# A change to a kernel

A Trainium2 kernel in raw Bass. Each change is traced through the code before it is run; then its result is given, and at the end why.

## The inputs

From the reference program:

~~~python
D_MODEL = 1024
BATCH = 1
SEQ = 1024
DEPTH = 1
HEAD_DIM = 64
Q_BLOCK = 128
EPS = 1e-6
A_HEADS = 8
A_W = A_HEADS * HEAD_DIM
B_HEADS = 8
B_W = B_HEADS * HEAD_DIM
B_Q_RANK = 256
B_KV_RANK = 128
IDX_HEADS = 8
IDX_DIM = 32
IDX_TOPK_MAX = 256
C_GROUPS = ((128, 1), (512, 4), (2048, 16))
C_HEADS_PER_GROUP = 4
C_HEADS = C_HEADS_PER_GROUP * len(C_GROUPS)
C_W = C_HEADS * HEAD_DIM
IN_WIDTHS = (A_W, A_W, A_W, A_HEADS, A_W,
             B_Q_RANK, B_KV_RANK, IDX_DIM, IDX_HEADS, B_W,
             C_W, C_W, C_W, C_W,
             D_MODEL, D_MODEL, D_MODEL)
D_IN = sum(IN_WIDTHS)
kernel_name = "hybrid_fox_dsa_dilated_gated"
F32 = jnp.float32
_drawn_inputs = setup_inputs
def setup_inputs(seed: int = 0) -> dict:
    key = jax.random.key(seed)
    ks = jax.random.split(key, 16)
    nrm = lambda k, shape, fan_in: jax.random.normal(k, shape, F32) * (fan_in ** -0.5)
    return {
        "x": jax.random.normal(ks[0], (BATCH, SEQ, D_MODEL), F32),
        "norm_g": 1.0 + 0.05 * jax.random.normal(ks[1], (DEPTH, D_MODEL), F32),
        "w_in": nrm(ks[2], (DEPTH, D_MODEL, D_IN), D_MODEL),
        "b_forget": 1.0 + 0.5 * jax.random.normal(ks[3], (DEPTH, A_HEADS), F32),
        "g_cq": 1.0 + 0.05 * jax.random.normal(ks[4], (DEPTH, B_Q_RANK), F32),
        "w_uq": nrm(ks[5], (DEPTH, B_Q_RANK, B_W), B_Q_RANK),
        "w_uq_idx": nrm(ks[6], (DEPTH, B_Q_RANK, IDX_HEADS * IDX_DIM), B_Q_RANK),
        "g_ckv": 1.0 + 0.05 * jax.random.normal(ks[7], (DEPTH, B_KV_RANK), F32),
        "w_ukv": nrm(ks[8], (DEPTH, B_KV_RANK, 2 * HEAD_DIM), B_KV_RANK),
        "w_a": nrm(ks[9], (DEPTH, A_W, D_MODEL), A_W),
        "w_b": nrm(ks[10], (DEPTH, B_W, D_MODEL), B_W),
        "w_c": nrm(ks[11], (DEPTH, C_W, D_MODEL), C_W),
        "w_o": nrm(ks[12], (DEPTH, D_MODEL, D_MODEL), D_MODEL),
        "final_g": 1.0 + 0.05 * jax.random.normal(ks[13], (D_MODEL,), F32),
    }
def setup_inputs(seed=0):
    import zlib
    import numpy as np
    out = dict(_drawn_inputs(seed))
    spreads = {}
    factors = {'g_ckv': 6.884}
    for name, (base, spread) in spreads.items():
        noise = np.random.default_rng([zlib.crc32(name.encode()), seed]).standard_normal(out[name].shape)
        drawn = base * np.exp(spread * noise) if base else spread * noise
        out[name] = __import__('jax').numpy.asarray(drawn.astype(out[name].dtype))
    for name, factor in factors.items():
        out[name] = (out[name] * factor).astype(out[name].dtype)
    return out
~~~

## The kernel

This version passes the check below. Parts that the changes do not touch are left out, as marked.

~~~python
from contextlib import ExitStack
import numpy as np
import concourse.bass as bass
from concourse import mybir
P = 128
D = 1024
T = 1024
KC = D // P
TB = T // P
HALF = 512
HD = 64
A_HEADS, B_HEADS, C_HEADS, IDX_HEADS = 8, 8, 12, 8
# ... lines 13 to 23 left out
COL, at = {}, 0
# ... lines 25 to 30 left out
ACTF = mybir.ActivationFunctionType
# ... lines 32 to 34 left out
RATE_B = 0.84
# ... lines 36 to 38 left out
SHARES = 3
PW = 432
NCH = {"a": 4, "b": 4, "c": 6}
def c_slope(h):
    return float(np.float32(2.0 ** (-8.0 * (h + 1) / C_HEADS)))
def build_plan():
    plan, uses, blocks = [], [0] * 4, []
    count = {"ring": 0, "tp": 0, "hs": 0, "S": 0, "L": 0, "unit": 0, "z": 0, "zt": 0, "qk": 0}
    tiles, unit_of_tp, units_seen, last_split = {}, [], [], {}
# ... lines 48 to 50 left out
    def ring():
        count["ring"] += 1
        return use(2 + count["ring"] % 2)
    def nxt(name, n=1):
        count[name] += n
        return count[name] - n
    def step(kind, **kw):
        plan.append((kind, kw))
        return kw
# ... lines 60 to 77 left out
    def tile_pieces(kind, c, src, chunks=KC, parts=1, **kw):
        u = [use(0), use(1)]
        tiles[kind, c] = u
# ... lines 81 to 95 left out
        for base in range(0, chunks, 4):
            nk = min(4, chunks - base)
            last = base + nk == chunks
# ... lines 99 to 116 left out
    def pump(pieces):
        waiting = len(soon)
        owed[0] += pieces
        while owed[0] >= 1 and fill:
            owed[0] -= 1
            flush_later()
            try:
                next(fill[0])
            except StopIteration:
                fill.pop(0)
                owed[0] += 1
                continue
            while waiting and soon:
                waiting -= 1
                soon.pop(0)()
        while waiting and soon:
            waiting -= 1
            soon.pop(0)()
        if not fill:
            owed[0] = 0.0
    def flush():
        while fill:
            pump(1)
        flush_later()
        flush_soon()
    picking = [("bit", n) for n in range(32)] + [("bound", 0), ("above", 0), ("above", 1), ("count", 0), ("equal", 0), ("equal", 1)]
    picking += [(kind, i) for i in range(2, TB) for kind in ("ties", "mask")]
    def pick():
# ... lines 145 to 188 stand in the diff
                step("q_split", ch=x["ch"], half=1)
            if s < n and x["br"] == "b" and x["ch"] + 1 < NCH["b"] and x["b"] == 6:
                step("q_split", ch=x["ch"] + 1, half=0)
            if x["br"] == "b" and s == 0:
                next(fill[0])
                owed[0] = 0.5
            elif x["br"] != "b" and s >= n:
                pump(1 if s == n else 0)
# ... lines 197 to 209 stand in the diff
                    flush()
                    fill.extend(qkv(br, ch + 1) if ch + 1 < NCH[br] else after())
            def v_turns(ch=ch):
# ... lines 213 to 219 stand in the diff
                for h in range(2 * ch, 2 * ch + 2) if ch else ():
# ... lines 221 to 228 stand in the diff
        for half in range(2):
            step("share_turn", br=br, half=half, use=ring())
    def merge(br):
        n = NCH[br]
        early = EARLY if br == "a" else 0
        for c in range(early, n):
            for piece, _ in enumerate(tile_pieces("z" + br, c, "h", br=br)):
# ... lines 236 to 255 left out
    def turn_back(half, parts, free=None):
# ... lines 257 to 294 left out
    for parts in ((0, 1), (2, 3)):
# ... lines 296 to 358 left out
    step("phase", name="a")
    attend("a", lambda: [tile_pieces("ea", c, "h") for c in range(EARLY)] + [merge("a")])
    step("phase", name="b")
# ... lines 362 to 368 stand in the diff
    fill.append(merge("b"))
    flush()
    step("phase", name="o")
    first_wo = len(blocks)
    for half in range(2):
        for cc in range(KC):
            blocks.append(dict(kind="wo", nk=4, c=cc, half=half))
# ... lines 376 to 387 left out
    plan = ordered
    return plan, blocks, dict(unit_of_tp=unit_of_tp, units=units_seen, tiles=tiles, first_wo=first_wo)
def hybrid_layer_kernel(nc, x, norm_g, w_in, b_forget, g_cq, w_uq, w_uq_idx, g_ckv, w_ukv, w_a, w_b, w_c, w_o, final_g,
                        out):
    plan, blocks, info = build_plan()
    tiles, units = info["tiles"], info["units"]
    with ExitStack() as ctx:
        def sb(name, shape, dt=F32, es=ctx):
# ... lines 396 to 401 left out
        def at(kib, name, shape, dt=F32):
            with ExitStack() as es:
                if kib:
                    sb(name + "_below", [P, int(kib * 256)], F32, es)
                return sb(name, shape, dt, es)
# ... lines 407 to 422 left out
        Y = {"c": at(0, "yc", [P, 6, T]), "a": at(0, "ya", [P, 4, T]), "b": at(64, "yb", [P, 4, T])}
# ... lines 424 to 426 left out
        def by_turns(tiles, channels):
            return [tiles[ch % len(tiles)] for ch in range(channels)]
        k_c = [hi_lo(k, f"kc{k}") for k in (16, 88, 80)]
        Q = {"c": by_turns([hi_lo(k, f"qc{k}") for k in (24, 36)], NCH["c"]),
             "a": by_turns([hi_lo(k, f"qa{k}") for k in (80, 16)], NCH["a"])}
        K = {"c": [k_c[0], k_c[1], k_c[0], k_c[1], k_c[2],
                   (at(64, "kc_high", [P, T], F32R)[:], at(72, "kc_low", [P, T], F32R)[:])],
             "a": by_turns([hi_lo(k, f"ka{k}") for k in (88, 56)], NCH["a"])}
# ... lines 435 to 441 stand in the diff
        bits, cand, keep, pos, val, thr, over, above, carry, need = (state[:, i, :] for i in range(10))
        pos, val, thr, over, need = (t.bitcast(F32) for t in (pos, val, thr, over, need))
        bmc = at(62, "bmc", [P, 2, 2 * P])
        negc = [at(k, f"negc{k}", [P, T]) for k in (64, 48, 52)]
        khb, qb, srow = at(80, "khb", [P, 2, T], F32R), at(88, "qb", [P, 2, 2, HALF], F32R), at(76, "srow", [P, T])
        statT, natS = at(24, "statT", [8, 3, T]), at(36, "natS", [P, TB, 3, 2, 4])
# ... lines 448 to 464 left out
        share_b = sb("share_b", [P, SHARES, HALF])
        ident = sb("ident", [P, P])
        tri_b = sb("tri_b", [P, P], BF16)
# ... lines 468 to 475 left out
        top8 = sb("top8", [P, 8])
        nmax = sb("nmax", [P, 8])
        ssq = sb("ssq", [P, TB])
# ... lines 479 to 484 stand in the diff
        banks8 = [slot[0][:, 0:HALF], slot[0][:, HALF:T], slot[1][:, 0:HALF], slot[1][:, HALF:T],
                  bank[2][:], bank[3][:], bank[0][:], bank[1][:]]
        qb_dram = nc.dram_tensor("qb_scratch", [B_HEADS // 2, P, T], F32, kind="Internal").ap()
        kb_dram = nc.dram_tensor("kb_scratch", [P, 2, T], F32R, kind="Internal").ap()
        vb_dram = nc.dram_tensor("vb_scratch", [P, TB, HD], F32, kind="Internal").ap()
        share_dram = {br: nc.dram_tensor(f"share_scratch_{br}", [C_HEADS, T], F32, kind="Internal").ap() for br in "cab"}
        cum_dram = nc.dram_tensor("cum_scratch", [A_HEADS, T], F32, kind="Internal").ap()
# ... lines 492 to 498 left out
        bank_full = [sem(f"bank_full{i}") for i in range(4)]
        bank_free = [sem(f"bank_free{i}") for i in range(4)]
        slot_full, slot_free, logit_ready = sem("slot_full"), sem("slot_free"), sem("logit_ready")
# ... lines 502 to 511 left out
        cum_stored, negc_in = sem("cum_stored"), [sem(f"negc_in{i}") for i in range(4)]
# ... lines 513 to 518 left out
        bias_ready = sem("bias_ready")
# ... lines 520 to 529 left out
        def full(eng, u):
            eng.wait_ge(bank_full[u[0]], u[1] + 1)
        def freed(eng, u):
            eng.wait_ge(bank_free[u[0]], u[1] + 1)
        def claim(pe, u):
            if u[1]:
                pe.wait_ge(bank_free[u[0]], u[1])
# ... lines 537 to 545 left out
        def block_done(eng, n):
            if blocks[n]["last"]:
                full(eng, blocks[n]["done"])
            else:
                eng.wait_ge(w_used, sum(not b["last"] for b in blocks[:n + 1]))
        loads, arrived = [], [0] * RAW
        for n, b in enumerate(blocks):
            rows = slice(b.get("base", 0) * P, (b.get("base", 0) + b["nk"]) * P)
            kind, c = b["kind"], b["c"]
            def cols(w, col, width=P):
# ... lines 556 to 584 left out
        def logit_bias(u, hh):
            if u["br"] == "a":
                return negc[(2 * u["ch"] + hh) % 4][:, 0:u["W"]]
            if u["br"] == "b":
                return score_of(u["b"])
            return bmc[:, hh, 0:P] if u["ch"] // 2 == 2 else bmc[:, hh, 2 * P - u["W"]:2 * P]
        def stats_of(u, hh):
# ... lines 592 to 603 stand in the diff
        for kind, a in plan:
            steps.setdefault(kind, []).append(a)
        last_low = {"w" + br: max(z["hs"] for z in steps["z_split"] if z["br"] == br) + 1 for br in "cab"}
        mix_base = {"a": 0, "b": 2 * KC}
        b_low = max(r["hs"] for r in steps["back"] if r["part"] < 3) + 1
        last_S, last_pv, last_logit = {}, {}, {}
# ... lines 610 to 616 stand in the diff
        stat_uses = [a["use"] for a in steps["stat_turn"]]
        def turned_room(eng, grp):
            if grp["tp"] >= PTS:
                full(eng, info["unit_of_tp"][grp["tp"] - PTS]["pv"])
# ... lines 621 to 634 left out
        def _(sp):
# ... lines 636 to 641 left out
            for j in range(4):
                for at_col, name, width in ((0, "cq", 384), (384, "kidx", 40), (424, "fa", 8)):
                    w = w_in[0, 2 * j * P:(2 * j + 2) * P, COL[name]:COL[name] + width].rearrange("(k p) c -> p k c", p=P)
                    sp.dma_start(pw_raw[:, 2 * j:2 * j + 2, at_col:at_col + width], w).then_inc(nat_in[j], 16)
# ... lines 646 to 666 left out
        def _(pool):
            g = nc.gpsimd
            chain = [0]
            def then(ins):
                chain[0] += 1
                ins.then_inc(pool_consts, 1)
                pool.wait_ge(pool_consts, chain[0])
# ... lines 674 to 701 left out
            for kind, a in plan:
                if kind == "phase":
# ... lines 704 to 714 left out
                    if a["name"] == "c":
                        bias = b_forget[0].rearrange("(o h) -> o h", o=1).to_broadcast([P, A_HEADS])
# ... lines 717 to 813 left out
        def _(pe):
# ... lines 815 to 819 left out
            for kind, a in plan:
# ... lines 821 to 878 left out
                elif kind == "gate_sums":
                    pe.wait_ge(gates_ready, 1)
                    for half, u in enumerate(a["u"]):
# ... lines 882 to 884 left out
                        ins.then_inc(bank_full[u[0]], 1)
                elif kind == "b_k":
                    pe.wait_ge(pw_low, 3)
                    for th, u in enumerate(a["u"]):
                        claim(pe, u)
                        ts = slice(th * HALF, (th + 1) * HALF)
                        split_product(bank[u[0]][:], ukv_hl[:, 0, 0:2, :], ukv_hl[:, 1, 0:2, :], ckv_hl[:, 0, ts],
                                      ckv_hl[:, 1, ts], True, True).then_inc(bank_full[u[0]], 1)
                elif kind == "b_v":
# ... lines 894 to 899 left out
                    ins.then_inc(bank_full[u[0]], 1)
                elif kind in ("b_q", "i_q"):
# ... lines 902 to 906 left out
                    ts, cols = slice(th * HALF, (th + 1) * HALF), slice(a["c"] * P, (a["c"] + 1) * P)
# ... lines 908 to 910 left out
                    ins.then_inc(bank_full[u[0]], 1)
                elif kind == "i_dots":
# ... lines 913 to 915 left out
                    if a["S"] >= 2:
                        pe.wait_ge(slot_free, a["S"] - 1)
# ... lines 918 to 920 left out
                    for i in a["rows"]:
                        W = (i + 1) * P
                        for c0 in range(0, W, HALF):
                            c1 = min(W, c0 + HALF)
# ... lines 925 to 927 left out
                    ins.then_inc(slot_full, 1)
                elif kind == "v_turn":
# ... lines 930 to 936 left out
                    ins.then_inc(bank_full[a["use"][0]], 1)
                elif kind == "logits":
                    br, W = a["br"], a["W"]
                    if br != "b" and a["b"] == 0:
                        for w in "qk":
                            for u in tiles[w + br, a["ch"]]:
# ... lines 943 to 948 left out
                    if br == "b":
                        tq = slice(a["b"] % 4 * P, (a["b"] % 4 + 1) * P)
                        qt, kt, first = (qb[:, a["b"] // 4, 0, :], qb[:, a["b"] // 4, 1, :]), (khb[:, 0, :], khb[:, 1, :]), 0
# ... lines 952 to 981 stand in the diff
                        first = a["b"] // 2 * 2
# ... lines 983 to 994 stand in the diff
                        pe.wait_ge(slot_free, units_c[-1]["S"] + 1)
                    for j in range(4):
                        b = 4 * a["half"] + j
                        ins = pe.transpose(bank[a["use"][0]][0:8, j * P:(j + 1) * P],
                                           stat[:, a["g"], b].rearrange("p a h -> p (a h)"), ident[:])
                    ins.then_inc(bank_full[a["use"][0]], 1)
                elif kind == "stat_back":
# ... lines 1002 to 1008 left out
                    ins.then_inc(bank_full[a["use"][0]], 1)
                elif kind == "share_turn":
# ... lines 1011 to 1018 left out
                    ins.then_inc(bank_full[a["use"][0]], 1)
                elif kind == "final":
                    pe.wait_ge(slot_free, a["S"])
                    for half in range(2):
# ... lines 1023 to 1026 left out
                        for cc, tb in order:
# ... lines 1028 to 1030 left out
                            if half == 0 and cc == 0 and tb >= 4:
                                b = (2, 3, 0, 1)[tb - 4]
                                pe.wait_ge(bank_free[b], a["uses"][b])
# ... lines 1034 to 1044 left out
        def _(act):
# ... lines 1046 to 1048 left out
            def then(ins):
                chain[0] += 1
                ins.then_inc(act_chain, 1)
                act.wait_ge(act_chain, chain[0])
# ... lines 1053 to 1071 left out
            for kind, a in plan:
# ... lines 1073 to 1079 left out
                elif kind == "x_norm":
# ... lines 1081 to 1083 left out
                    first, last = a["blocks"]
# ... lines 1085 to 1137 left out
                elif kind == "gate_sums":
                    for half, u in enumerate(a["u"]):
                        full(act, u)
                        A(f_cum[:, half * HALF:(half + 1) * HALF], bank[u[0]][0:A_HEADS, :], ACTF.Copy,
                          scale=-1.0).then_inc(bank_free[u[0]], 1)
                elif kind == "b_k":
                    for th, u in enumerate(a["u"]):
                        full(act, u)
                        A(iq_hl[1][:, 0, th * HALF:(th + 1) * HALF], bank[u[0]][:], ACTF.Copy).then_inc(high_ready, 1)
                elif kind == "b_v":
                    u = a["u"][0]
                    full(act, u)
                    A(v_st[:].rearrange("p b d -> p (b d)"), bank[u[0]][:], ACTF.Copy).then_inc(bank_free[u[0]], 1)
                elif kind == "q_split":
                    ch, half = a["ch"], a["half"]
                    act.wait_ge(qb_in[half], 16 * (ch + 1))
                    A(qb[:, half, 0, :], qb[:, half, 1, :].bitcast(F32), ACTF.Copy).then_inc(q_high, 1)
                elif kind in ("b_q", "i_q"):
                    c, th, u = a["c"], a["th"], a["u"]
                    if kind == "b_q":
# ... lines 1158 to 1161 left out
                        dst, scale, done_sem = bq_raw[:], qs[:, c:c + 1], bank_free[u[0]]
                    else:
                        if c:
                            act.wait_ge(kv_spilled, 32)
                        dst, scale, done_sem = iq_hl[c][:, 0, :], 1.0, high_ready
                    full(act, u)
                    A(dst[:, th * HALF:(th + 1) * HALF], bank[u[0]][:], ACTF.Copy, scale=scale).then_inc(done_sem, 1)
                elif kind == "i_dots":
                    act.wait_ge(slot_full, a["S"] + 1)
                    if a["n"] >= RELUS:
                        act.wait_ge(relu_used, a["n"] - RELUS + 1)
                    W = sum((i + 1) * P for i in a["rows"])
                    A(relu_t[:, a["n"] % RELUS, 0:W], slot[a["S"] % 2][:, 0:W], ACTF.Relu).then_inc(slot_free, 1)
                elif kind in ("qc", "qa", "kc", "ka", "vc", "va"):
                    br, what, th = kind[1], kind[0], a["th"]
                    if what == "v" and a["c"] and th == 0:
                        full(act, tiles["V" + br, a["c"] - 1, 1])
                    elif kind == "vc" and th == 0:
                        act.wait_ge(kv_spilled, 32)
                    elif what != "v" and a["c"] >= 2 and th == 0:
                        act.wait_ge(slot_full, last_S[br, a["c"] - 2] + 1)
                    elif br == "a" and a["c"] == 0 and th == 0:
                        act.wait_ge(slot_full, last_S["c", NCH["c"] - (1 if what == "v" else 2)] + 1)
# ... lines 1185 to 1193 left out
                    if what == "v":
                        ins.then_inc(bank_free[th], 1)
                    else:
                        ins.then_inc(qk_high, 1)
                elif kind == "v_turn":
# ... lines 1199 to 1202 left out
                    A(V[br][a["ch"] % 2][:, 4 * a["half"]:4 * a["half"] + 4, :].rearrange("p b c -> p (b c)"), bank[a["use"][0]][:],
                      ACTF.Copy).then_inc(bank_free[a["use"][0]], 1)
                elif kind == "logits":
                    if a["br"] == "c" and a["b"] == 0:
                        g = a["ch"] // 2
                        if a["ch"]:
                            act.wait_ge(logit_ready, last_logit["c", a["ch"] - 1] + 1)
                        else:
                            act.wait_ge(pool_consts, 12)
                        m = band if g < 2 else pairs
                        for hh in range(2):
                            A(bmc[:, hh, 0:m.shape[1]], m, ACTF.Copy,
# ... lines 1215 to 1226 stand in the diff
                    u = a["unit"]
                    for grp in u["groups"][a["groups"]]:
                        b = grp["use"][0]
                        n = len(grp["parts"])
                        full(act, grp["use"])
                        turned_room(act, grp)
                        A(PT[u["br"]][:, grp["tp"] % PTS, 0:n, :].rearrange("p c q -> p (c q)"), bank[b][:, 0:n * P],
                          ACTF.Copy).then_inc(bank_free[b], 1)
# ... lines 1235 to 1241 stand in the diff
                    elif br == "c" and ch // 2 == 1:
# ... lines 1243 to 1249 stand in the diff
                        W = P * (j + 3)
                        A(idle_out[:, 0:W], score_of(j + 2), ACTF.Sign, bias=cand[:, j:j + 1].bitcast(F32), scale=-1.0,
                          accum_out=val[:, j:j + 1]).then_inc(act_counted, 1)
                        counted += 1
                        act.wait_ge(act_counted, counted)
                elif kind == "stat_turn":
                    if a["half"] == 0:
                        full(act, a["use"])
                        y, src = stat_rows(a)
                        A(y, src, ACTF.Copy).then_inc(bank_free[a["use"][0]], 1)
                elif kind == "stat_back":
                    full(act, a["use"])
                    A(natS[:].rearrange("p i g a h -> p (i g a h)"), bank[a["use"][0]][:, 0:TB * 24],
                      ACTF.Copy).then_inc(bank_free[a["use"][0]], 1)
                    act.wait_ge(share_diff, 1)
                    A(eS[:], eS[:], ACTF.Exp).then_inc(share_exp, 1)
                elif kind == "share_turn":
                    full(act, a["use"])
                    n = C_HEADS if a["br"] == "c" else A_HEADS
                    A(share_rows[a["br"]][0:n, a["half"] * HALF:(a["half"] + 1) * HALF], bank[a["use"][0]][0:n, :],
                      ACTF.Copy).then_inc(share_rows_full, 1)
                    act.wait_ge(share_rows_full, 2 * "cab".index(a["br"]) + a["half"] + 1)
                    act.sem_inc(bank_free[a["use"][0]], 1)
                elif kind == "z":
                    br, c, th = a["br"], a["c"], a["th"]
                    full(act, a["u"][th])
                    if a["held"] is not None:
                        act.wait_ge(low_ready, a["held"] + 1)
                    A(tm[:, 2 * th, :], bank[th][:], ACTF.Tanh, scale=0.5).then_inc(z_tanh, 1)
                elif kind == "z_early":
# ... lines 1280 to 1284 left out
                    A(tm_early[:, th, :], bank[th][:], ACTF.Tanh, scale=0.5).then_inc(z_tanh, 1)
                elif kind == "z_split":
                    th = a["th"]
                    act.wait_ge(z_mul, a["zn"] + 1)
                    A(YH[a["br"]][:, a["c"], th * HALF:(th + 1) * HALF], tm[:, 2 * th + 1, :], ACTF.Copy).then_inc(high_ready, 1)
                elif kind == "g":
# ... lines 1291 to 1298 left out
                    A(gate_of(br, c, th), bank[th][:], ACTF.Tanh, scale=0.5).then_inc(bank_free[th], 1)
                elif kind == "m_split":
# ... lines 1301 to 1304 left out
                    A(hs[:, 0, cc, :], mT[:, cc, :], ACTF.Copy, scale=0.25).then_inc(m_high, 1)
                elif kind == "final":
                    for cc in range(KC):
                        if cc >= KC - 2:
                            A(hs[:, 0, cc, :], mT[:, cc, :], ACTF.Copy, scale=0.25).then_inc(m_high, 1)
# ... lines 1310 to 1312 left out
                    for b in range(TB):
                        act.wait_ge(o_free, b + 1)
                        A(junk_o[:, 0:HALF], xo[b][:, 0:HALF], ACTF.Square, accum_out=top8[:, b:b + 1]).then_inc(o_ssq_first, 1)
                        act.wait_ge(res_ready, b + 1)
                        A(junk_o[:, HALF:D], xo[b][:, HALF:D], ACTF.Square, accum_out=ssq[:, b:b + 1]).then_inc(o_ssq, 1)
# ... lines 1318 to 1322 left out
        def _(dve):
# ... lines 1324 to 1326 left out
            def then(ins):
                chain[0] += 1
                ins.then_inc(dve_chain, 1)
                dve.wait_ge(dve_chain, chain[0])
# ... lines 1331 to 1343 left out
            def next_bit(n):
                if n == 0:
                    dve.wait_ge(pool_causal, PICKS)
                    for j in range(PICKS):
                        W = P * (j + 3)
# ... lines 1349 to 1362 left out
            def count(j, op):
                W = P * (j + 3)
# ... lines 1365 to 1373 left out
            for kind, a in plan:
# ... lines 1375 to 1382 left out
                elif kind == "x_norm":
# ... lines 1384 to 1387 left out
                    first, last = a["blocks"]
# ... lines 1389 to 1439 left out
                elif kind == "x_turn":
# ... lines 1441 to 1447 left out
                    ins.then_inc(bank_free[b], 1)
# ... lines 1449 to 1455 left out
                elif kind == "gates":
                    dve.wait_ge(bias_in, 16)
                    v.tensor_tensor(f_sum[:], fnat, f_bias[:, 0:1, :].to_broadcast([P, TB, A_HEADS]), ALU.add).then_inc(
# ... lines 1459 to 1462 left out
                elif kind == "gate_sums":
                    for u in a["u"]:
                        freed(dve, u)
                    v.tensor_tensor_scan(f_cum[:], f_cum[:], f_cum[:], 0.0, ALU.add, ALU.max).then_inc(cum_ready, 1)
                elif kind in ("qc", "kc", "qa", "ka"):
# ... lines 1468 to 1474 left out
                    v.scalar_tensor_tensor(to, src, SCALE if kind[0] == "q" else 1.0, was.bitcast(F32),
                                           ALU.mult, ALU.subtract).then_inc(bank_free[th], 1)
                elif kind == "b_k":
# ... lines 1478 to 1481 left out
                    for th, u in enumerate(a["u"]):
                        dve.wait_ge(low_ready, a["hs"] + th + 1)
                        dve.sem_inc(bank_free[u[0]], 1)
# ... lines 1485 to 1489 left out
                elif kind == "i_q":
# ... lines 1491 to 1495 left out
                    dve.sem_inc(bank_free[u[0]], 1)
                elif kind == "i_dots":
                    dve.wait_ge(slot_free, a["S"] + 1)
# ... lines 1499 to 1501 left out
                    for i in a["rows"]:
                        W, w = (i + 1) * P, wnat[:, i, a["h"]:a["h"] + 1]
# ... lines 1504 to 1506 left out
                        else:
                            ins = v.scalar_tensor_tensor(score_of(i), part, w, score_of(i), ALU.mult, ALU.add)
                        to += W
                    ins.then_inc(relu_used, 1)
                    if a["h"] == IDX_HEADS - 1:
# ... lines 1512 to 1530 stand in the diff
                    for j in range(PICKS):
                        if j not in BY_ACT:
                            then(count(j, ALU.is_lt))
                elif kind == "bound":
                    next_bit(32)
                    then(v.tensor_scalar(above, bits, 0xFFFF, None, ALU.bitwise_and))
                    then(v.tensor_scalar(above, above, 1.0, None, ALU.add))
# ... lines 1538 to 1560 left out
                elif kind == "ties":
                    i, j, W = a["n"], a["n"] - 2, P * (a["n"] + 1)
# ... lines 1563 to 1566 left out
                elif kind == "mask":
                    i, j, W = a["n"], a["n"] - 2, P * (a["n"] + 1)
# ... lines 1569 to 1573 left out
                elif kind == "stat_turn":
                    if a["half"] == 1:
                        full(dve, a["use"])
                        y, src = stat_rows(a)
                        v.tensor_copy(y, src).then_inc(bank_free[a["use"][0]], 1)
                elif kind == "stat_back":
                    freed(dve, a["use"])
                    nm = [natS[:, :, g, 0, :] for g in range(3)]
                    dn = [natS[:, :, g, 1, :] for g in range(3)]
# ... lines 1583 to 1682 left out
def kernel(**inputs):
# ... lines 1684 to 1689 left out
    for name in _INS:
        a = _np.ascontiguousarray(inputs[name])
        arrays[f"in_{name}_dram"] = a
        args.append(nc.dram_tensor(f"in_{name}_dram", a.shape, _mybir.dt.from_np(a.dtype), kind="ExternalInput").ap())
    for i, (shape, dtype) in enumerate(_OUTS):
        dt = _mybir.dt.from_np(_np.dtype(dtype))
        args.append(nc.dram_tensor(f"out_{i}_dram", shape, dt, kind="ExternalOutput").ap())
# ... lines 1697 to 1699 left out
~~~

## The check

Each version is built for the chip and then run in the instruction-level simulator with its race detector on. The run must end, and the outputs must be finite and agree with the reference within bounds. A version can fail by a data race, a semaphore race, a deadlock, NaN or inf, wrong values, a read of memory that it has not written, or a refusal by the build. The simulator fills memory that was never written with NaN and refuses most reads of bytes that still belong to an earlier tile.

## Change 1, to the kernel above

~~~diff
--- before.py
+++ after.py
@@ -145,44 +145,52 @@
         if picking:
             kind, n = picking.pop(0)
             step(kind, n=n)
-    def pair_run(units, before, rate):
-        n = len(units)
+    def pair_run(runs, before, rate):
+        n = len(runs)
         defer[0] = True
         for s in range(n + 2):
             for f in before.get(s, []):
                 f()
             def logits():
-                x = units[s]
-                x["slots"] = 2 if x["W"] > HALF else 1
-                x.update(S=nxt("S", x["slots"]), L=nxt("L", 2), unit=nxt("unit"))
-                units_seen.append(x)
-                plan.append(("logits", x))
-            def turn(x, groups):
-                for g in x["groups"][groups]:
+                run, wide = runs[s], sum(x["W"] for x in runs[s])
+                slots = 2 if wide > HALF else 1
+                first_S, first_L, col = nxt("S", slots), nxt("L", 2 * len(run)), 0
+                for k, x in enumerate(run):
+                    x.update(slots=slots, S=first_S, L=[first_L + k, first_L + len(run) + k], col=col,
+                             last=x is run[-1], run=run, held=runs[s - 1][0] if s else None)
+                    col += x["W"]
+                    units_seen.append(x)
+                    plan.append(("logits", x))
+            def turn(run, groups):
+                for g in run[0]["groups"][groups]:
                     g.update(use=ring(), tp=nxt("tp"))
-                    unit_of_tp.append(x)
-                step("turn", unit=x, groups=groups)
-            between = s < n and s >= 1 and units[s - 1]["W"] > HALF
+                    unit_of_tp.append(run[0])
+                step("turn", unit=run[0], groups=groups)
+            between = 1 <= s < n and runs[s - 1][0]["slots"] == 2
             if s < n and not between:
                 logits()
             if s >= 2:
-                units[s - 2]["pv"] = ring()
-                plan.append(("pv", units[s - 2]))
+                pv = ring()
+                for x in runs[s - 2]:
+                    x["pv"] = pv
+                    plan.append(("pv", x))
             if 1 <= s <= n:
-                x = units[s - 1]
-                parts = [(hh, c) for hh in range(2) for c in range(x["W"] // P)]
-                x["groups"] = [dict(parts=parts[g0:g0 + 4]) for g0 in range(0, len(parts), 4)]
+                parts = [(x["b"], hh, c) for x in runs[s - 1] for hh in range(2) for c in range(x["W"] // P)]
+                groups = [dict(parts=parts[g0:g0 + 4]) for g0 in range(0, len(parts), 4)]
+                for x in runs[s - 1]:
+                    x["groups"] = groups
                 if between:
-                    turn(x, slice(0, 2))
+                    turn(runs[s - 1], slice(0, 2))
                     logits()
-                    turn(x, slice(2, None))
+                    turn(runs[s - 1], slice(2, None))
                 else:
-                    turn(x, slice(0, None))
+                    turn(runs[s - 1], slice(0, None))
             if s < n:
-                plan.append(("exp", units[s]))
-                if units[s]["br"] == "c" and s % 2 == 1:
+                plan.append(("exp", runs[s][-1]))
+                if runs[s][0]["br"] == "c":
                     pick()
-            x = units[min(s, n - 1)]
+            x = runs[min(s, n - 1)][-1]
+            many = len(runs[min(s, n - 1)])
             if s < n and x["br"] == "a" and x["ch"] == NCH["a"] - 1 and x["b"] in (5, 6):
                 step("q_split", ch=0, half=x["b"] - 5)
             if s < n and x["br"] == "b" and x["ch"] and x["b"] == 2:
@@ -197,13 +205,13 @@
             elif x["br"] == "a" and x["ch"] == NCH["a"] - 1:
                 pump(1 if x["b"] >= 3 else 0)
             elif x["br"] == "c" and x["ch"] in (0, NCH["c"] - 1):
-                pump(1.25 if x["ch"] == 0 else 1.375)
+                pump(many * (1.25 if x["ch"] == 0 else 1.375))
             else:
-                pump(2 * rate)
+                pump(many * 2 * rate)
             flush_later()
         defer[0] = False
     def attend(br, after):
-        units, before = [], {}
+        runs, before = [], {}
         for ch in range(NCH[br]):
             def next_fill(ch=ch):
                 if br != "c" or ch:
@@ -213,7 +221,7 @@
                 for half in range(2):
                     tiles["V" + br, ch, half] = ring()
                     step("v_turn", br=br, ch=ch, half=half, use=tiles["V" + br, ch, half])
-            at = len(units)
+            at = len(runs)
             before.setdefault(at, []).append(next_fill)
             before.setdefault(at + 1, []).append(v_turns)
             if br == "a":
@@ -221,8 +229,12 @@
                     before.setdefault(at - 7 + 2 * (h % 2), []).append(lambda h=h: step("gate_row", h=h))
             for b in range(TB):
                 W = {0: P * min(b + 1, 2), 1: P * (b % 2 + 1), 2: P}[ch // 2] if br == "c" else P * (b + 1)
-                units.append(dict(br=br, ch=ch, b=b, W=W))
-        pair_run(units, before, 0.8)
+                x = dict(br=br, ch=ch, b=b, W=W)
+                if b % 2 and br == "c":
+                    runs[-1].append(x)
+                else:
+                    runs.append([x])
+        pair_run(runs, before, 0.8)
     def qkv(br, ch, parts=1):
         return [tile_pieces(w + br, ch, "h", parts=parts) for w in "qkv"]
     def share_turns(br):
@@ -362,7 +374,7 @@
     defer[0] = True
     next(fill[0])
     share_turns("a")
-    pair_run([dict(br="b", ch=ch, b=b, W=(b + 1) * P) for ch in range(NCH["b"]) for b in range(TB)], {}, RATE_B)
+    pair_run([[dict(br="b", ch=ch, b=b, W=(b + 1) * P)] for ch in range(NCH["b"]) for b in range(TB)], {}, RATE_B)
     share_turns("b")
     flush()
     step("phase", name="b_merge")
@@ -435,7 +447,7 @@
         V = {"c": [at(k, f"vc{k}", [P, TB, P]) for k in (32, 44)], "a": [at(k, f"va{k}", [P, TB, P]) for k in (68, 24)],
              "b": at(96, "vb", [P, TB, HD])}
         VT = {"c": at(48, "vtc", [P, T]), "a": at(72, "vta", [P, T])}
-        PR = {"c": at(52, "pc", [P, 2, 2 * P]), "a": at(28, "pa", [P, 2, T]), "b": at(32, "pb", [P, 2, T])}
+        PR = {"a": at(28, "pa", [P, 2, T]), "b": at(32, "pb", [P, 2, T])}
         PT = {"c": at(54, "ptc", [P, 4, 4, P]), "a": at(36, "pta", [P, 4, 4, P]), "b": at(40, "ptb", [P, 4, 4, P])}
         idle_out, ties = at(96, "idle_out", [P, T], BF16), at(96, "ties", [P, T], F16)
         idle_out8, state = at(71, "idle_out8", [P, 6 * P], U8), at(71.75, "state", [P, 10, PICKS], I32)
@@ -479,6 +491,7 @@
         rstd = sb("rstd", [P, 3, TB])
         qs = sb("qs", [P, B_HEADS // 2])
         negc.insert(1, negc_rows)
+        PR["c"] = share_b[:, 0:2, :]
         fg, junk_o, last_gate = score[:, 0:D], score[:, D:2 * D], score[:, 2 * D:3 * D]
         bank = [psum(f"bank{i}", HALF) for i in range(4)]
         slot = [psum(f"slot{i}", T) for i in range(2)]
@@ -592,12 +605,12 @@
             if u["br"] == "c":
                 h4 = 2 * (u["ch"] % 2) + hh
                 return stat[:, u["ch"] // 2, u["b"], 0, h4:h4 + 1], stat[:, u["ch"] // 2, u["b"], 1, h4:h4 + 1]
-            k, h = (u["L"] + hh) % 8, 2 * u["ch"] + hh
+            k, h = u["L"][hh] % 8, 2 * u["ch"] + hh
             return nmax[:, k:k + 1], den[:, u["b"], h:h + 1]
         def slot_of(u, hh):
             if u["slots"] == 2:
-                return u["S"] + hh, slot[(u["S"] + hh) % 2][:, 0:u["W"]]
-            return u["S"], slot[u["S"] % 2][:, hh * HALF:hh * HALF + u["W"]]
+                return u["S"] + hh, slot[(u["S"] + hh) % 2][:, u["col"]:u["col"] + u["W"]]
+            return u["S"], slot[u["S"] % 2][:, hh * HALF + u["col"]:hh * HALF + u["col"] + u["W"]]
         def last_slot(u):
             return u["S"] + u["slots"] - 1
         steps = {}
@@ -610,7 +623,7 @@
         for u in units:
             last_S[u["br"], u["ch"]] = last_slot(u)
             last_pv[u["br"], u["ch"]] = u["pv"]
-            last_logit[u["br"], u["ch"]] = u["L"] + 1
+            last_logit[u["br"], u["ch"]] = u["L"][1]
         last_share_c = [a["zn"] for a in steps["z_product"] if a["br"] == "c"][-1]
         first_share_a = next(a["k"] for a in steps["share"] if a["br"] == "a")
         units_c = [u for u in units if u["br"] == "c"]
@@ -952,30 +965,34 @@
                     else:
                         tq, qt, kt = slice(a["b"] * P, (a["b"] + 1) * P), Q[br][a["ch"]], K[br][a["ch"]]
                         first = first_key(a)
-                    for c0 in range(0, W, HALF):
-                        c1 = min(W, c0 + HALF)
+                    edges = [0] + [e - a["col"] for e in range(HALF, T, HALF) if a["col"] < e < a["col"] + W] + [W]
+                    for c0, c1 in zip(edges, edges[1:]):
                         for n, (qp, kp) in enumerate(((0, 0), (0, 1), (1, 0))):
                             for hh in range(2):
                                 rows = slice(HD * hh, HD * hh + HD)
                                 ins = pe.matmul(slot_of(a, hh)[1][:, c0:c1], qt[qp][rows, tq],
                                                 kt[kp][rows, first + c0:first + c1], start=n == 0, stop=n == 2)
-                                if n == 2 and c1 == W and (hh or a["slots"] == 2):
+                                if n == 2 and c1 == W and a["last"] and (hh or a["slots"] == 2):
                                     ins.then_inc(slot_full, 1)
                 elif kind == "turn":
                     u = a["unit"]
                     pe.wait_ge(slot_free, last_slot(u) + 1)
+                    col = {x["b"]: x["col"] for x in units if (x["br"], x["ch"]) == (u["br"], u["ch"])}
                     for grp in u["groups"][a["groups"]]:
                         claim(pe, grp["use"])
-                        for j, (row, c) in enumerate(grp["parts"]):
+                        for j, (b, row, c) in enumerate(grp["parts"]):
+                            at_col = col[b] + c * P
                             ins = pe.transpose(bank[grp["use"][0]][:, j * P:(j + 1) * P],
-                                               PR[u["br"]][:, row, c * P:(c + 1) * P], ident[:])
+                                               PR[u["br"]][:, row, at_col:at_col + P], ident[:])
                         ins.then_inc(bank_full[grp["use"][0]], 1)
                 elif kind == "pv":
-                    for grp in a["groups"]:
-                        freed(pe, grp["use"])
-                    if a["br"] != "b":
-                        freed(pe, tiles["V" + a["br"], a["ch"], 1])
-                    claim(pe, a["pv"])
+                    if a["col"] == 0:
+                        for grp in a["groups"]:
+                            freed(pe, grp["use"])
+                        if a["br"] != "b":
+                            freed(pe, tiles["V" + a["br"], a["ch"], 1])
+                        claim(pe, a["pv"])
+                    out = slice(a["b"] % 2 * P, a["b"] % 2 * P + P)
                     n = a["W"] // P
                     first = a["b"] + 1 - n
                     if a["br"] == "c" and a["ch"] // 2 == 1:
@@ -983,12 +1000,13 @@
                     at_part = {part: (grp["tp"] % PTS, j) for grp in a["groups"] for j, part in enumerate(grp["parts"])}
                     for c in range(n):
                         for hh in range(2):
-                            t, j = at_part[hh, c]
+                            t, j = at_part[a["b"], hh, c]
                             cols = slice(HD * hh, HD * hh + HD)
                             values = V["b"][:, c, :] if a["br"] == "b" else V[a["br"]][a["ch"] % 2][:, first + c, cols]
-                            ins = pe.matmul(bank[a["pv"][0]][cols, 0:P], values, PT[a["br"]][:, t, j, :],
+                            ins = pe.matmul(bank[a["pv"][0]][cols, out], values, PT[a["br"]][:, t, j, :],
                                             start=c == 0, stop=c == n - 1)
-                    ins.then_inc(bank_full[a["pv"][0]], 1)
+                    if a["last"]:
+                        ins.then_inc(bank_full[a["pv"][0]], 1)
                 elif kind == "stat_turn":
                     claim(pe, a["use"])
                     if a["g"] == 0 and a["half"] == 0:
@@ -1215,12 +1233,14 @@
                               scale=float(np.float32(c_slope(2 * a["ch"] + hh)) * np.float32(C_GROUPS[g][1]))
                               ).then_inc(bias_ready, 1)
                 elif kind == "exp":
-                    if a["unit"]:
-                        full(act, units[a["unit"] - 1]["groups"][-1]["use"])
+                    if a["held"] is not None:
+                        full(act, a["held"]["groups"][-1]["use"])
                     for hh in range(2):
-                        act.wait_ge(logit_ready, a["L"] + hh + 1)
-                        mx, dn = stats_of(a, hh)
-                        ins = A(PR[a["br"]][:, hh, 0:a["W"]], slot_of(a, hh)[1], ACTF.Exp, bias=mx, scale=-1.0, accum_out=dn)
+                        act.wait_ge(logit_ready, a["L"][hh] + 1)
+                        for x in a["run"]:
+                            mx, dn = stats_of(x, hh)
+                            ins = A(PR[x["br"]][:, hh, x["col"]:x["col"] + x["W"]], slot_of(x, hh)[1], ACTF.Exp, bias=mx,
+                                    scale=-1.0, accum_out=dn)
                         if hh or a["slots"] == 2:
                             ins.then_inc(slot_free, 1)
                 elif kind == "turn":
@@ -1235,7 +1255,7 @@
                 elif kind == "pv":
                     br, ch, b = a["br"], a["ch"], a["b"]
                     full(act, a["pv"])
-                    y, src = Y[br][:, ch, :], bank[a["pv"][0]][:, 0:P]
+                    y, src = Y[br][:, ch, :], bank[a["pv"][0]][:, b % 2 * P:b % 2 * P + P]
                     if br == "c" and ch // 2 == 2:
                         y = y.rearrange("q (u c) -> q c u", c=16)[:, 2 * b:2 * b + 2, :]
                         src = src.rearrange("q (c u) -> q c u", c=2)
@@ -1243,7 +1263,9 @@
                         y = y.rearrange("q (x r) -> q r x", r=4)[:, b // 2, (b % 2) * P:(b % 2 + 1) * P]
                     else:
                         y = y[:, b * P:(b + 1) * P]
-                    A(y, src, ACTF.Copy).then_inc(bank_free[a["pv"][0]], 1)
+                    ins = A(y, src, ACTF.Copy)
+                    if a["last"]:
+                        ins.then_inc(bank_free[a["pv"][0]], 1)
                 elif kind == "bit":
                     act.wait_ge(cand_ready, a["n"] + 1)
                     for j in BY_ACT:
@@ -1512,19 +1534,22 @@
                         dve.wait_ge(relu_used, a["n"] + 1)
                         dve.sem_inc(score_done, len(a["rows"]))
                 elif kind == "logits":
+                    if not a["last"]:
+                        continue
                     for hh in range(2):
-                        slope = 2.0 ** (-(2 * a["ch"] + hh + 1)) if a["br"] == "b" else 1.0
-                        s, o = slot_of(a, hh)
-                        dve.wait_ge(slot_full, s + 1)
-                        if a["br"] == "a" and a["b"] == 0:
-                            dve.wait_ge(negc_in[(2 * a["ch"] + hh) % 4], 16 * (a["ch"] // 2 + 1))
-                        if a["br"] == "c" and a["b"] == 0:
-                            dve.wait_ge(bias_ready, 2 * a["ch"] + hh + 1)
-                        if a["br"] == "a":
-                            diagonal = o[:, a["W"] - P:a["W"]]
-                            then(v.tensor_tensor(diagonal, diagonal, tri_b[:], ALU.add))
-                        v.tensor_tensor_reduce(o, o, logit_bias(a, hh), -slope, 0.0, ALU.add, ALU.min,
-                                               stats_of(a, hh)[0]).then_inc(logit_ready, 1)
+                        dve.wait_ge(slot_full, slot_of(a, hh)[0] + 1)
+                        for x in a["run"]:
+                            slope = 2.0 ** (-(2 * x["ch"] + hh + 1)) if x["br"] == "b" else 1.0
+                            o = slot_of(x, hh)[1]
+                            if x["br"] == "a" and x["b"] == 0:
+                                dve.wait_ge(negc_in[(2 * x["ch"] + hh) % 4], 16 * (x["ch"] // 2 + 1))
+                            if x["br"] == "c" and x["b"] == 0:
+                                dve.wait_ge(bias_ready, 2 * x["ch"] + hh + 1)
+                            if x["br"] == "a":
+                                diagonal = o[:, x["W"] - P:x["W"]]
+                                then(v.tensor_tensor(diagonal, diagonal, tri_b[:], ALU.add))
+                            v.tensor_tensor_reduce(o, o, logit_bias(x, hh), -slope, 0.0, ALU.add, ALU.min,
+                                                   stats_of(x, hh)[0]).then_inc(logit_ready, 1)
                 elif kind == "bit":
                     next_bit(a["n"])
                     dve.wait_ge(cand_ready, a["n"] + 1)
~~~

### Trace

1. The diff, hunk by hunk.
   - `pair_run` works on runs (lists of units). `S`, `L`, `col`, `last`, `run` and `held` are set per unit. There is one `pv` bank use per run, and groups are shared.
   - Picks come once per c run, and pump rates are scaled by `many`.
   - `attend` pairs c blocks b and b+1. b's call wraps single units.
   - `PR["c"]` moves from 52 KiB to `share_b[:, 0:2, :]`.
   - `stats_of`, `slot_of` and `last_logit` use `L[hh]` and `col`.
   - PE: logit pieces by `edges`, `slot_full` only on `last`, turn columns, pv output columns `b % 2 * P`, `bank_full` only on `last`.
   - ACT: exp over the run with `held`, pv source columns, `bank_free` only on `last`.
   - DVE: logits handled only at `last`, looping over the run.

2. Widths. Group 0 has runs of 128+256=384, then 256+256=512. Group 1 has 128+256=384. Group 2 has 128+128=256. `wide > HALF` is false even at 512, so every c run has `slots=1`. Each hh uses its own 512-column half of the slot, exactly one bank. The largest slice is `hh*HALF + 256 + 256`, which ends at the half's end.

3. `edges`. For c with col=256, W=256, the test `col < 512 < 512` fails, so the piece is [0,256]. For a with W=1024, col=0, edges are 0, 512, 1024, as the old loop gave. With W=512 there is one piece. No matmul crosses a bank.

4. Does the second unit's `start` destroy the first unit's logits in the same bank? It clears written-bits over the bank, but the Trainium skill (PSUM page) states that only bits are cleared, not data. Unit 0's three products have already ended with n=2 before unit 1's first matmul, so nothing further accumulates onto it. hh=0 and hh=1 lie in different banks here.

5. PV bank. Unit b even writes columns 0:128 and unit b odd 128:256, on rows 0:64 and 64:128. Unit odd's `start=c == 0` comes after unit even's last matmul; within a unit the hh halves are different quadrants. ACT reads `b % 2 * P`, the same columns. For a and b, single runs use the same odd/even formula on both sides.

6. `slot_full` and `slot_free` counts. A c run takes one S; PE increments once, at n=2, hh=1 of the last unit. The same skill page says matmuls start and complete in program order, so that increment covers unit 0. DVE skips the first unit with `if not a["last"]: continue`, then waits `S+1`. ACT increments `slot_free` once, after hh=1's last exp, which the turn awaits as `last_slot(u) + 1`. For slots=2, both hh increment on both sides, as required by S and S+1.

7. `logit_ready`. The first c run has first_L=0: x0 gets L=[0,2], x1 gets [1,3]. DVE increments in the order hh0 x0, hh0 x1, hh1 x0, hh1 x1. ACT exp runs on x1 and waits 2 then 4, which covers both units of that hh. Could ACT read a bank DVE is still writing? Exp hh=0 starts only after both hh=0 reduces; DVE is then in hh=1's bank. `last_logit = u["L"][1]` gives 3, plus 1 is 4, the run's full count; the bmc rewrite waits for the channel's last. For a single run L=[f, f+1], the old numbers, so the `nmax` index is unchanged.

8. The bias wait keeps its trigger: b=0 is the first member of a run, and the inner loop tests `x["b"] == 0`. ACT still sees a `("logits", x)` entry with b=0 and writes bmc before the exp entry, so there is no cycle.

9. `PR["c"]` has one buffer. Exp of run s waits `full(act, a["held"]["groups"][-1]["use"])`, the last transpose of run s-1, set through shared `groups`. PE finishes transposes in order, so all reads precede the overwrite. Those turns stand before exp(s) in `pair_run`'s emission, and the bank copies they need stand there too.

10. `held` is None at s=0 of a and b, where `a["unit"]` formerly gave a wait on the previous phase. Is something lost? a's `pa` covers 28–36 KiB, over qc low and vc; b's `pb` covers 32–40, over `pa` row 1 and `pta`. Their earlier readers are PE logits, turns and pv of the preceding `pair_run`. The first exp waits `logit_ready`, hence `slot_full`, hence a PE matmul issued after those. In-order PE completion closes it. `PR["c"]` itself is not touched by a's exp.

11. `share_b` as the new PR. Shape [P,3,512] fp32 gives [P,2,512]: the largest column end is 512, enough. It is created before `PR["c"] = ...`, and every column transposed has been written by that run's exp. Its normal writer is the share broadcast. c's shares come from the denominators: `stat_turn` waits `slot_free` for `units_c[-1]`, then stat_back, then `share_turn` on PE, ACT rows, DRAM. Could the broadcast land before the last c turn reads? That last turn is at s=n on PE, and a `share_turn` later in the plan would complete after it. The positions of the c share steps and of the loads are left out, so the exact wait is not visible. Apart from the exp, no printed line writes `share_b` during c attention.

12. Turn columns. Parts are `(b, hh, c)`; `col[b] + c * P` for b=3 in group 0 is 256 and 384. At most 8 parts make two groups. ACT uses only `len(parts)`. `at_part[a["b"], hh, c]` matches the keys.

13. PT room. With two groups a run and `tp % PTS`, taking four PT slots from the [P,4,4,P] shape, turn(s-1) needs run s-3's pv, which is emitted before it. For a at b=7, four groups need b=6's pv, emitted just before at that same s. `unit_of_tp` holds `run[0]`, whose `pv` equals the run's. No cycle arises.

14. Bank use counts. `ring()` is called once per run for pv; PE claims on `col == 0`; one `bank_full` on last; ACT waits it for both units and frees once on last. Nothing else is emitted between the two pv entries. The second unit inherits the group waits, being later on PE.

15. Fill timing. Middle c steps pump 3.2 instead of 1.6 twice. Could a `vc` tile reach ACT's wait on `V c-1` before that v_turn is in the plan? `owed` returns to 0 at the flush, so only three pieces run at the channel's first step. Each tile loops over two bases, so if each base yields at least once, q and k take at least four, and v_turns stands before the next step's pump. The yields are left out. v_turns at `at+1` still precede pv at `at+2`. Picks are 24 either way (24 runs, or odd s of 48).

16. Names. `out = slice(...)` in the PE body is local there; no printed PE line uses the DRAM `out`. In the plan's entries `"unit"` remains only as the turn's keyword. AP slicing of `PR["c"]` has the form already used for `K` tiles.

17. Forecast: no printed line yields a fault. The riskiest access is exp writing `share_b`; `stat_turn`'s wait on `units_c[-1]` and in-order PE put the share chain behind it, with only the load placement unseen. The regrouped counts agree on all engines, so a pass is expected.

Verdict before the run: it passes the check (chance of passing: 82 in 100).

### Result

The version passed the check. It also gave the right result on a Trainium2 chip.

## Why change 1 passed

A near version failed with a data race:

~~~text
PsumBankConflict: PSUM bank conflict (core 0): Activation READ(slot0) and the earlier DVE WRITE(slot0) both use PSUM bank 4, partitions 0-31, and nothing orders them: the earlier instruction is DVE instruction #186 and engine Activation is only synchronized with DVE instructions through #183.
[cut]
~~~

From that version to this one (the hunks that bear on the fault; 2 others are left out):

~~~diff
--- before.py
+++ after.py
@@ -155,8 +155,8 @@
                 run, wide = runs[s], sum(x["W"] for x in runs[s])
                 slots = 2 if wide > HALF else 1
-                first_S, col = nxt("S", slots), 0
-                for x in run:
-                    x.update(slots=slots, S=first_S, L=nxt("L", 2), unit=nxt("unit"), col=col, last=x is run[-1],
-                             held=runs[s - 1][0] if s else None)
+                first_S, first_L, col = nxt("S", slots), nxt("L", 2 * len(run)), 0
+                for k, x in enumerate(run):
+                    x.update(slots=slots, S=first_S, L=[first_L + k, first_L + len(run) + k], col=col,
+                             last=x is run[-1], run=run, held=runs[s - 1][0] if s else None)
                     col += x["W"]
                     units_seen.append(x)
@@ -187,6 +187,5 @@
                     turn(runs[s - 1], slice(0, None))
             if s < n:
-                for x in runs[s]:
-                    plan.append(("exp", x))
+                plan.append(("exp", runs[s][-1]))
                 if runs[s][0]["br"] == "c":
                     pick()
@@ -1238,8 +1237,10 @@
                         full(act, a["held"]["groups"][-1]["use"])
                     for hh in range(2):
-                        act.wait_ge(logit_ready, a["L"] + hh + 1)
-                        mx, dn = stats_of(a, hh)
-                        ins = A(PR[a["br"]][:, hh, a["col"]:a["col"] + a["W"]], slot_of(a, hh)[1], ACTF.Exp, bias=mx, scale=-1.0, accum_out=dn)
-                        if a["last"] and (hh or a["slots"] == 2):
+                        act.wait_ge(logit_ready, a["L"][hh] + 1)
+                        for x in a["run"]:
+                            mx, dn = stats_of(x, hh)
+                            ins = A(PR[x["br"]][:, hh, x["col"]:x["col"] + x["W"]], slot_of(x, hh)[1], ACTF.Exp, bias=mx,
+                                    scale=-1.0, accum_out=dn)
+                        if hh or a["slots"] == 2:
                             ins.then_inc(slot_free, 1)
                 elif kind == "turn":
@@ -1534,17 +1535,20 @@
                         dve.sem_inc(score_done, len(a["rows"]))
                 elif kind == "logits":
+                    if not a["last"]:
+                        continue
                     for hh in range(2):
-                        slope = 2.0 ** (-(2 * a["ch"] + hh + 1)) if a["br"] == "b" else 1.0
-                        s, o = slot_of(a, hh)
-                        dve.wait_ge(slot_full, s + 1)
-                        if a["br"] == "a" and a["b"] == 0:
-                            dve.wait_ge(negc_in[(2 * a["ch"] + hh) % 4], 16 * (a["ch"] // 2 + 1))
-                        if a["br"] == "c" and a["b"] == 0:
-                            dve.wait_ge(bias_ready, 2 * a["ch"] + hh + 1)
-                        if a["br"] == "a":
-                            diagonal = o[:, a["W"] - P:a["W"]]
-                            then(v.tensor_tensor(diagonal, diagonal, tri_b[:], ALU.add))
-                        v.tensor_tensor_reduce(o, o, logit_bias(a, hh), -slope, 0.0, ALU.add, ALU.min,
-                                               stats_of(a, hh)[0]).then_inc(logit_ready, 1)
+                        dve.wait_ge(slot_full, slot_of(a, hh)[0] + 1)
+                        for x in a["run"]:
+                            slope = 2.0 ** (-(2 * x["ch"] + hh + 1)) if x["br"] == "b" else 1.0
+                            o = slot_of(x, hh)[1]
+                            if x["br"] == "a" and x["b"] == 0:
+                                dve.wait_ge(negc_in[(2 * x["ch"] + hh) % 4], 16 * (x["ch"] // 2 + 1))
+                            if x["br"] == "c" and x["b"] == 0:
+                                dve.wait_ge(bias_ready, 2 * x["ch"] + hh + 1)
+                            if x["br"] == "a":
+                                diagonal = o[:, x["W"] - P:x["W"]]
+                                then(v.tensor_tensor(diagonal, diagonal, tri_b[:], ALU.add))
+                            v.tensor_tensor_reduce(o, o, logit_bias(x, hh), -slope, 0.0, ALU.add, ALU.min,
+                                                   stats_of(x, hh)[0]).then_inc(logit_ready, 1)
                 elif kind == "bit":
                     next_bit(a["n"])
~~~

The place most easily broken is the shared PSUM bank. Both units of a c run keep their logits for one `hh` in the same half of a slot, which is one bank, while DVE reduces in place and ACT reads for the exp.

The rule comes from the PSUM skill page: two engines may not use one bank and quadrant at once, even at different columns. The simulator's message reports the same rule.

In the near version DVE handled `x0` fully (`hh` 0, then 1) before `x1`. The exp of `x0` waited only `a["L"] + hh + 1`, which is 1 for the first run. ACT could therefore read bank 4 while DVE's reduce of `x1`, `hh` 0, was still to write it. The message fits: DVE #186 writes slot0, and Activation is synchronized only through #183. It does not name the units, so that pair is likely.

Now DVE skips until `last` and loops `hh` outside `for x in a["run"]`. `L=[first_L + k, first_L + len(run) + k]` numbers the increments in that order. The one exp entry per run is the last unit, and it waits `a["L"][hh] + 1`: 2 and then 4. Both reduces of a bank are done before ACT's first read of it, and DVE then works in the other bank.

The old kernel was protected by having one unit per slot half.

The trace in hindsight. The forecast was right. Step 7 decided it: it numbered the increments [0,2] and [1,3], found the waits 2 and 4, and asked whether ACT could read a bank that DVE still writes. That is the near version's fault. Step 10's list of what `pa` lies over is incomplete: it leaves out `statT`, placed at 24 KiB and 12 KiB long, whose uses stand mostly in lines left out. Step 11 left the placement of the c share loads into `share_b` open because those lines are left out, and step 15 assumed at least one yield per base. The passing run reported no race on `share_b` and no deadlock, which settles both for this version. The trace named no fault.

To carry over. When two units are packed into one PSUM bank, check that the reader's semaphore wait covers the last in-place write of every unit in that bank, and that the writer's loop order matches the numbering of its increments.
